# A change to a kernel

A Trainium2 kernel in Tile for eight cores. Each change is traced through the code before it is run; then its result is given, and at the end why.

## The inputs

From the reference program:

~~~python
D_MODEL = 1024
BATCH = 1
SEQ = 1024
DEPTH = 1
SSM_EXPAND = 2
SSM_D_INNER = SSM_EXPAND * D_MODEL
SSM_HEAD_DIM = 64
SSM_HEADS = SSM_D_INNER // SSM_HEAD_DIM
SSM_GROUPS = 4
SSM_HEADS_PER_GROUP = SSM_HEADS // SSM_GROUPS
SSM_D_STATE = 128
SSM_CONV = 4
SSM_CHUNK = 128
SSM_BC_DIM = SSM_GROUPS * SSM_D_STATE
SSM_CONV_DIM = SSM_D_INNER + 2 * SSM_BC_DIM
SSM_NORM_GROUP = SSM_D_INNER // SSM_GROUPS
SSM_DT_MIN = 0.001
SSM_DT_MAX = 0.1
LRU_WIDTH = 1280
LRU_BLOCKS = 10
LRU_BLOCK = LRU_WIDTH // LRU_BLOCKS
LRU_CONV = 4
LRU_C = 8.0
FFN_HIDDEN = -(-8 * D_MODEL // (3 * 256)) * 256
RMS_EPS = 1e-6
N_GATES = 2 * D_MODEL
IN_PROJ_DIM = N_GATES + SSM_D_INNER + SSM_CONV_DIM + SSM_HEADS + 2 * LRU_WIDTH
IN_SPLITS = (
    N_GATES,
    N_GATES + SSM_D_INNER,
    N_GATES + SSM_D_INNER + SSM_CONV_DIM,
    N_GATES + SSM_D_INNER + SSM_CONV_DIM + SSM_HEADS,
    N_GATES + SSM_D_INNER + SSM_CONV_DIM + SSM_HEADS + LRU_WIDTH,
)
~~~

The reference program's inputs, by name, type and shape, before any split over the cores:

~~~text
x: bfloat16 [1, 1024, 1024]
norm1_w: bfloat16 [1, 1024]
w_in: bfloat16 [1, 1024, 9760]
b_branch_gate: bfloat16 [1, 2048]
ssm_conv_w: bfloat16 [1, 4, 3072]
ssm_conv_b: bfloat16 [1, 3072]
ssm_dt_bias: bfloat16 [1, 32]
ssm_a_log: bfloat16 [1, 32]
ssm_d: bfloat16 [1, 32]
ssm_norm_w: bfloat16 [1, 2048]
w_out_ssm: bfloat16 [1, 2048, 1024]
lru_conv_w: bfloat16 [1, 4, 1280]
lru_conv_b: bfloat16 [1, 1280]
lru_w_r: bfloat16 [1, 10, 128, 128]
lru_b_r: bfloat16 [1, 1280]
lru_w_i: bfloat16 [1, 10, 128, 128]
lru_b_i: bfloat16 [1, 1280]
lru_lambda: bfloat16 [1, 1280]
w_out_lru: bfloat16 [1, 1280, 1024]
w_out: bfloat16 [1, 1024, 1024]
norm2_w: bfloat16 [1, 1024]
w_ffn_in: bfloat16 [1, 1024, 5632]
w_ffn_out: bfloat16 [1, 2816, 1024]
norm_f_w: bfloat16 [1024]
~~~

## The kernel

This version passes the check below.

~~~python
from concourse import mybir
import concourse.bass as bass
from concourse.kernels.custom_comms.mesh import (
    tile_mesh_allgather_device,
    tile_mesh_alltoall_device,
)
from concourse.libnrt import PhysicalAddress, logical_to_physical_core_id
from concourse.replica_groups import get_dma_mask_from_physical
AF = mybir.ActivationFunctionType
ALU = mybir.AluOpType
ET = mybir.EngineType
BF = mybir.dt.bfloat16
F32 = mybir.dt.float32
EPS = 1e-6
GROUPS = [list(range(8))]
KB = 1024
def input_shard_spec():
    return {"x": (None, ("core_a", "core_b", "hbm"), None)}
def kernel(tc, ins, outs):
    nc = tc.nc
    pid = nc.partition_id()
    with tc.sbuf_pool(name="cst", bufs=1) as cst_p, tc.sbuf_pool(name="mem", bufs=1) as mem, \
            tc.psum_pool(name="psb", bufs=3) as psb_p, tc.psum_pool(name="pss", bufs=2) as pss_p:
        with tc.manual_schedule(engines={ET.PE, ET.Activation, ET.DVE, ET.SP, ET.Pool}):
            body(tc, nc, pid, ins, outs, cst_p, mem, psb_p, pss_p)
def body(tc, nc, pid, ins, outs, cst_p, mem, psb_p, pss_p):
    grp = pid // 2
    quad = pid // 4
    out = outs[0]
    V, S, G, T, SY = nc.vector, nc.scalar, nc.gpsimd, nc.tensor, nc.sync
    def big(name):
        return psb_p.tile([128, 1024], F32, name=name, tag="big")
    def sm(shape, dt, name):
        return pss_p.tile(shape, dt, name=name, tag="sm")
    def at(off_kb, shape, dt, name):
        return mem.tile(shape, dt, name=name, offset=int(off_kb * KB))
    def cst(shape, dt, name):
        return cst_p.tile(shape, dt, name=name)
    xown = cst([128, 1024], BF, "xown")
    SY.dma_start(out=xown[:], in_=ins["x"][0])
    srow = cst([32, 128], BF, "srow")
    SY.dma_start(out=srow[24:32, :], in_=ins["norm1_w"][0].rearrange("(r c) -> r c", c=128))
    wv = ins["w_in"][0].rearrange("(k p) n -> p k n", p=128)
    wdt = cst([128, 8, 4], BF, "wdt")
    def load_w(w, off, n):
        SY.dma_start(out=w[:], in_=wv[:, :, bass.ds(off, n)])
    lx_o = [pid * 128, quad * 128 + 1024]
    wB = at(92, [128, 8, 128], BF, "wB")
    wC = at(94, [128, 8, 128], BF, "wC")
    wX = at(96, [128, 8, 256], BF, "wX")
    wZ = at(100, [128, 8, 256], BF, "wZ")
    wLX = [at(104 + 2 * b, [128, 8, 128], BF, "wLX%d" % b) for b in range(2)]
    wLY = [at(108 + 2 * b, [128, 8, 128], BF, "wLY%d" % b) for b in range(2)]
    wG = [at(112 + 2 * b, [128, 8, 128], BF, "wG%d" % b) for b in range(2)]
    SY.dma_start(out=srow[0:16, :], in_=ins["ssm_norm_w"][0].rearrange("(r c) -> r c", c=128))
    SY.dma_start(out=srow[16:24, :], in_=ins["norm2_w"][0].rearrange("(r c) -> r c", c=128))
    load_w(wB, grp * 128 + 6144, 128)
    SY.dma_start(out=wdt[:], in_=wv[:, :, bass.ds(pid * 4 + 7168, 4)])
    load_w(wC, grp * 128 + 6656, 128)
    S.preload_act_table_set("natural_log_exp_and_others")
    ones_f = cst([128, 128], F32, "ones_f")
    V.memset(ones_f[:], 1.0)
    ident_f = cst([128, 128], F32, "ident_f")
    G.affine_select(out=ident_f[:], in_=ones_f[:], pattern=[[-1, 128]], compare_op=ALU.is_equal,
                    fill=0.0, base=0, channel_multiplier=1)
    tri_f = cst([128, 128], F32, "tri_f")
    G.affine_select(out=tri_f[:], in_=ones_f[:], pattern=[[1, 128]], compare_op=ALU.is_ge,
                    fill=0.0, base=0, channel_multiplier=-1)
    prow = cst([128, 128], BF, "prow")
    V.memset(prow[:], 0.0)
    eps_c = cst([128, 1], F32, "eps_c")
    V.memset(eps_c[:], EPS)
    nhalf = cst([128, 4], F32, "nhalf")
    V.memset(nhalf[:], -0.5)
    ident = cst([128, 128], BF, "ident")
    V.tensor_copy(ident[:], ident_f[:])
    cw, cb = ins["ssm_conv_w"][0], ins["ssm_conv_b"]
    lw = ins["lru_conv_w"][0]
    for q in range(2):
        S.dma_start(out=prow[4 * q:4 * q + 4, :], in_=cw[:, bass.ds(pid * 256 + 128 * q, 128)])
    for q in range(2):
        S.dma_start(out=prow[8 + 4 * q:12 + 4 * q, :], in_=cw[:, bass.ds(grp * 128 + 2048 + 512 * q, 128)])
    hs = at(116, [128, 8, 128], BF, "hs")
    jk = at(118, [128, 1024], BF, "jk")
    ss = cst([128, 2], F32, "ss")
    rs = cst([128, 1], F32, "rs")
    S.activation(jk[:, 0:512], xown[:, 0:512], AF.Square, accum_out=ss[:, 0:1])
    V.scalar_tensor_tensor(jk[:, 512:1024], xown[:, 512:1024], 1.0, xown[:, 512:1024], op0=ALU.mult, op1=ALU.mult,
                           accum_out=ss[:, 1:2])
    V.tensor_tensor(rs[:], ss[:, 0:1], ss[:, 1:2], op=ALU.add)
    S.activation(rs[:], rs[:], AF.Ln, scale=1.0 / 1024, bias=eps_c[:])
    S.activation(rs[:], rs[:], AF.Exp, scale=-0.5)
    pt2 = sm([128, 32], BF, "pt2")
    T.transpose(pt2[:], srow[:], ident[0:32, 0:32])
    scol = cst([128, 32], F32, "scol")
    V.tensor_copy(scol[:, 24:32], pt2[:, 24:32])
    xn = at(120, [128, 1024], BF, "xn")
    for hf in range(2):
        V.tensor_scalar(xn[:, 512 * hf:512 * hf + 512], xown[:, 512 * hf:512 * hf + 512], rs[:], None, op0=ALU.mult)
    hT = [at(76 + 4 * i, [128, 8, 2, 128], BF, "hT%d" % i) for i in range(4)]
    for i in range(2):
        pT = sm([128, 4, 128], BF, "pT")
        for kk in range(4):
            k = 4 * i + kk
            T.transpose(pT[:, kk, :], xn[:, 128 * k:128 * k + 128], ident[:])
        V.tensor_tensor(hs[:, 4 * i:4 * i + 4, :], pT[:], scol[:, 24 + 4 * i:28 + 4 * i].unsqueeze(2).to_broadcast([128, 4, 128]),
                        op=ALU.mult)
    with tc.collective(replica_groups=GROUPS, shared_outs=[h_[:] for h_ in hT], sems=4) as cc:
        for i in range(4):
            cc.remote_dma_broadcast_einops(hT[i][:].rearrange("p r k t -> p r (k t)"),
                                           hs[:, 2 * i:2 * i + 2, :].rearrange("p k t -> p (k t)"),
                                           remote_sem=cc.sems[i], repeat="R p f -> S p R f")
        for i in range(4):
            cc.wait_inc(cc.sems[i], 16, acquire=[hT[i][:]])
    dtb = cst([128, 4], BF, "dtb")
    alog = cst([128, 4], BF, "alog")
    G.dma_start(out=dtb[:], in_=ins["ssm_dt_bias"][0, bass.ds(pid * 4, 4)].partition_broadcast(128))
    G.dma_start(out=alog[:], in_=ins["ssm_a_log"][0, bass.ds(pid * 4, 4)].partition_broadcast(128))
    S.dma_start(out=prow[16:18, :], in_=cb[0, bass.ds(pid * 256, 256)].rearrange("(q c) -> q c", c=128))
    S.dma_start(out=prow[18:20, :], in_=cb[0].rearrange("(g c) -> g c", c=512)[4:6, bass.ds(grp * 128, 128)])
    for i, nm in enumerate(("lru_conv_b", "lru_b_r", "lru_b_i", "lru_lambda")):
        G.dma_start(out=prow[32 + 10 * i:42 + 10 * i, :], in_=ins[nm][0].rearrange("(r c) -> r c", c=128))
    G.dma_start(out=prow[72:112, :], in_=lw.rearrange("k (r c) -> (k r) c", c=128))
    G.dma_start(out=prow[20:22, :], in_=ins["b_branch_gate"][0].rearrange("(b c) -> b c", b=2)[:, bass.ds(pid * 128, 128)])
    dsk = cst([128, 2], BF, "dsk")
    for q in range(2):
        for hh in range(2):
            G.dma_start(out=dsk[64 * hh:64 * hh + 64, q:q + 1],
                        in_=ins["ssm_d"][0, bass.ds(pid * 4 + 2 * q + hh, 1)].partition_broadcast(64))
    nf_b = cst([128, 1024], BF, "nf_b")
    V.tensor_copy(wX[:, 0, 0:1], hT[1][:, 0, 0, 0:1])
    load_w(wX, pid * 256 + 4096, 256)
    load_w(wZ, pid * 256 + 2048, 256)
    for b in range(2):
        load_w(wLX[b], lx_o[b] + 7200, 128)
    wr = cst([128, 4, 128], BF, "wr")
    for b in range(2):
        row = pid if b == 0 else quad + 8
        for m, nm in enumerate(("lru_w_r", "lru_w_i")):
            SY.dma_start(out=wr[:, 2 * b + m, :], in_=ins[nm][0, bass.ds(row, 1)].rearrange("h i j -> i (h j)"))
    for b in range(2):
        load_w(wLY[b], lx_o[b] + 8480, 128)
    for b in range(2):
        load_w(wG[b], pid * 128 + 1024 * b, 128)
    hl = cst([128, 128], BF, "hl")
    V.memset(hl[:], 0.0)
    ub = [at(182 + 2.0625 * i, [128, 1028], BF, "ub%d" % i) for i in range(2)]
    for u in ub:
        V.memset(u[:, 0:4], 0.0)
    i2 = cst([128, 32], BF, "i2")
    V.memset(i2[:], 0.0)
    V.tensor_tensor(i2[0:64, :], ident_f[0:64, 0:32], ident_f[0:64, 32:64], op=ALU.add)
    ni2 = cst([128, 32], BF, "ni2")
    V.tensor_scalar(ni2[:], i2[:], -1.0, None, op0=ALU.mult)
    ones = cst([128, 128], BF, "ones")
    V.tensor_copy(ones[:], ones_f[:])
    negmask = cst([128, 128], BF, "negmask")
    V.tensor_scalar(negmask[:], tri_f[:], 1.0, 1e30, op0=ALU.subtract, op1=ALU.mult)
    def proj_k(ps, w, j, ks, hfs=(0, 1)):
        for hf in hfs:
            o = ps[:, 512 * hf:512 * hf + 512].rearrange("p (r t) -> p r t", r=4)
            for k in ks:
                T.matmul(o, w[:, k, 128 * j:128 * j + 128], hT[k // 2][:, 4 * hf:4 * hf + 4, k % 2, :], start=(k == 0), stop=(k == 7))
    def proj(w, j, name):
        ps = big(name)
        proj_k(ps, w, j, range(8))
        return ps
    pB = big("pB")
    pC = big("pC")
    for i in range(4):
        proj_k(pB, wB, 0, (2 * i, 2 * i + 1))
        if i < 3:
            proj_k(pC, wC, 0, (2 * i, 2 * i + 1))
    pdt = sm([128, 8, 4], F32, "pdt")
    for c in range(8):
        for k in range(8):
            T.matmul(pdt[:, c, :], hT[k // 2][:, c, k % 2, :], wdt[:, k, :], start=(k == 0), stop=(k == 7))
    aexp = cst([128, 4], F32, "aexp")
    S.activation(aexp[:], alog[:], AF.Exp)
    proj_k(pC, wC, 0, (6, 7))
    pX0 = big("pX0")
    proj_k(pX0, wX, 0, range(8), (0,))
    pt = sm([128, 128], BF, "pt")
    T.transpose(pt[:], prow[:], ident[:])
    pcol = cst([128, 128], F32, "pcol")
    lcol = cst([128, 2, 8], F32, "lcol")
    dt = cst([128, 8, 4], F32, "dt")
    x1 = cst([128, 8, 4], F32, "x1")
    e1 = cst([128, 8, 4], F32, "e1")
    V.tensor_tensor(x1[:], pdt[:], dtb[:].unsqueeze(1).to_broadcast([128, 8, 4]), op=ALU.add)
    V.tensor_scalar(e1[:], x1[:], -1.0, None, op0=ALU.mult)
    V.tensor_tensor(e1[:], e1[:], x1[:], op=ALU.min)
    S.activation(e1[:], e1[:], AF.Exp)
    S.activation(e1[:], e1[:], AF.Ln, bias=1.0)
    V.tensor_copy(pcol[:], pt[:])
    ws = at(24, [128, 16, 1024], BF, "ws")
    wl = at(56, [128, 10, 1024], BF, "wl")
    wsv = ins["w_out_ssm"][0].rearrange("(k p) n -> p k n", p=128)
    V.tensor_copy(ws[:, 0, 0:1], pcol[:, 0:1])
    for i in range(2):
        SY.dma_start(out=ws[:, 8 * i:8 * i + 8], in_=wsv[:, 8 * i:8 * i + 8])
    SY.dma_start(out=wl[:], in_=ins["w_out_lru"][0].rearrange("(k p) n -> p k n", p=128))
    SY.dma_start(out=nf_b[:], in_=ins["norm_f_w"][:].partition_broadcast(128))
    pl_ = pcol[:, 32:112].rearrange("p (i b) -> p i b", b=10)
    for b in range(2):
        V.tensor_copy(lcol[:, b, :].unsqueeze(2), pl_[:, :, bass.ds(pid if b == 0 else quad + 8, 1)])
    nl = cst([128, 2], F32, "nl")
    V.tensor_scalar(nl[:], lcol[:, :, 3], -1.0, None, op0=ALU.mult)
    nab = cst([128, 2], F32, "nab")
    V.tensor_tensor(nab[:], nl[:], lcol[:, :, 3], op=ALU.min)
    V.scalar_tensor_tensor(dt[:], x1[:], 0.0, e1[:], op0=ALU.max, op1=ALU.add)
    S.activation(nab[:], nab[:], AF.Exp)
    S.activation(nab[:], nab[:], AF.Ln, bias=1.0)
    dA = cst([128, 8, 4], F32, "dA")
    V.scalar_tensor_tensor(dA[:], dt[:], -1.0, aexp[:].unsqueeze(1).to_broadcast([128, 8, 4]), op0=ALU.mult, op1=ALU.mult)
    pcs = sm([128, 2, 32], F32, "pcs")
    dA2 = dA[:].rearrange("p c h -> p (c h)")
    proj_k(pX0, wX, 0, range(8), (1,))
    T.matmul(pcs[:, 0, :], tri_f[:], dA2, start=True, stop=True)
    T.matmul(pcs[:, 1, :], ones_f[:], dA2, start=True, stop=True)
    csb = cst([128, 2, 32], F32, "csb")
    V.tensor_copy(csb[:], pcs[:])
    V.tensor_copy(hl[:, 0:32], csb[:, 0, :])
    V.tensor_tensor(hl[:, 32:64], csb[:, 0, :], hl[:, 0:32], op=ALU.subtract)
    dec = cst([128, 32], F32, "dec")
    V.tensor_tensor(dec[:], csb[:, 1, :], csb[:, 0, :], op=ALU.subtract)
    S.activation(dec[:], dec[:], AF.Exp)
    cd = cst([128, 8, 4], F32, "cd")
    S.activation(cd[:].rearrange("p c h -> p (c h)"), csb[:, 1, :], AF.Exp)
    S.preload_act_table_set("silu_and_others")
    def late_params():
        V.tensor_copy(scol[:, 0:24], pt3[:, 0:24])
        V.scalar_tensor_tensor(ch[:], nl[:], 0.0, nab[:], op0=ALU.max, op1=ALU.add)
        V.tensor_scalar(ch[:], ch[:], 4.0, None, op0=ALU.mult)
        V.tensor_scalar(nch[:], ch[:], -1.0, None, op0=ALU.mult)
        V.tensor_scalar(hb[:], lcol[:, :, 1:3], 0.5, None, op0=ALU.mult)
        V.tensor_scalar(hg[:], pcol[:, 20:22], 0.5, None, op0=ALU.mult)
        V.tensor_copy(dsk_f[:], dsk[:])
    dtd = cst([128, 8, 4], F32, "dtd")
    ch = cst([128, 2], F32, "ch")
    nch = cst([128, 2], F32, "nch")
    hb = cst([128, 2, 2], F32, "hb")
    hg = cst([128, 2], F32, "hg")
    dsk_f = cst([128, 2], F32, "dsk_f")
    csr = cst([128, 128], BF, "csr")
    cnt = [0]
    accs = [at(186.25 + 2 * i, [128, 1024], BF, "acc%d" % i) for i in range(2)]
    pp = [at(132 + 2 * i, [128, 1024], BF, "pp%d" % i) for i in range(3)]
    def evict(ps, w3, bc):
        n_ = cnt[0] % 2
        cnt[0] += 1
        S.copy(ub[n_][:, 4:1028], ps[:])
        S.activation(accs[n_][:], ps[:], AF.Identity, scale=w3, bias=bc)
        return ub[n_], accs[n_]
    def conv(ua, wcol, dst):
        u, acc = ua
        for t in range(3):
            V.tensor_scalar(pp[t][:], u[:, t + 1:t + 1025], wcol(t), None, op0=ALU.mult)
        V.tensor_tensor(pp[0][:], pp[0][:], pp[1][:], op=ALU.add)
        V.tensor_tensor(acc[:], acc[:], pp[2][:], op=ALU.add)
        V.tensor_tensor(acc[:] if dst is None else dst, pp[0][:], acc[:], op=ALU.add)
        return acc
    def scol_(i):
        return lambda t: pcol[:, 4 * i + t:4 * i + t + 1]
    def lcol_(b):
        return lambda t: lcol[:, b, 4 + t:5 + t]
    def evict_s(ps, i):
        return evict(ps, pcol[:, 4 * i + 3:4 * i + 4], pcol[:, 16 + (i if i < 2 else i):17 + i])
    def evict_l(ps, b):
        return evict(ps, lcol[:, b, 7:8], lcol[:, b, 0:1])
    Bs = at(154, [128, 1024], BF, "Bs")
    Cs = at(156, [128, 1024], BF, "Cs")
    xs = at(158, [128, 2, 1024], BF, "xs")
    zs = at(162, [128, 2, 1024], BF, "zs")
    cbm = at(166, [128, 1024], BF, "cbm")
    bt = at(168, [128, 8, 128], BF, "bt")
    xdt = at(170, [128, 8, 256], BF, "xdt")
    xde = at(174, [128, 8, 256], BF, "xde")
    st = at(178, [128, 8, 256], BF, "st")
    uB = evict_s(pB, 2)
    uC = evict_s(pC, 3)
    a = conv(uB, scol_(2), None)
    S.activation(Bs[:], a[:], AF.Silu)
    pr = sm([128, 128], BF, "pr")
    T.transpose(pr[:], hl[:], ident[:])
    pt3 = sm([128, 32], BF, "pt3")
    T.transpose(pt3[:], srow[:], ident[0:32, 0:32])
    V.tensor_copy(csr[:], pr[:])
    V.tensor_tensor(dtd[:], dt[:], dec[:].rearrange("p (c h) -> p c h", h=4), op=ALU.mult)
    a = conv(uC, scol_(3), None)
    uX0 = evict_s(pX0, 0)
    S.activation(Cs[:], a[:], AF.Silu)
    pX1 = proj(wX, 1, "pX1")
    late_params()
    a = conv(uX0, scol_(0), None)
    uX1 = evict_s(pX1, 1)
    S.activation(xs[:, 0, :], a[:], AF.Silu)
    pZ0 = proj(wZ, 0, "pZ0")
    a = conv(uX1, scol_(1), None)
    S.activation(zs[:, 0, :], pZ0[:], AF.Silu)
    S.activation(xs[:, 1, :], a[:], AF.Silu)
    pcb = big("pcb")
    pbt = sm([128, 8, 128], BF, "pbt")
    for c in range(8):
        sl = slice(128 * c, 128 * c + 128)
        T.matmul(pcb[:, sl], Bs[:, sl], Cs[:, sl], start=True, stop=True)
        T.transpose(pbt[:, c, :], Bs[:, sl], ident[:])
    V.tensor_copy(bt[:], pbt[:])
    pZ1 = proj(wZ, 1, "pZ1")
    S.copy(cbm[:], pcb[:])
    S.activation(zs[:, 1, :], pZ1[:], AF.Silu)
    S.preload_act_table_set("exp_and_others")
    Eh = [at(138 + 2 * h, [128, 1024], BF, "E%d" % h) for h in range(4)]
    Lh = [at(146 + 2 * h, [128, 1024], BF, "L%d" % h) for h in range(4)]
    def decay_mm(h):
        pe = big("pe")
        for c in range(8):
            j = 4 * c + h
            sl = slice(128 * c, 128 * c + 128)
            T.matmul(pe[:, sl], i2[:, j:j + 1].to_broadcast([128, 128]), csr[:], start=True, stop=True)
        pl = big("pl")
        for c in range(8):
            j = 4 * c + h
            sl = slice(128 * c, 128 * c + 128)
            T.matmul(pl[:, sl], i2[:, j:j + 1].to_broadcast([128, 128]), csr[:], start=True, stop=False)
            T.matmul(pl[:, sl], csr[:], ni2[:, j:j + 1].to_broadcast([128, 128]), start=False, stop=False)
            T.matmul(pl[:, sl], ident[:], negmask[:], start=False, stop=True)
        S.activation(Eh[h][:], pe[:], AF.Exp)
        S.activation(Lh[h][:], pl[:], AF.Exp)
        G.tensor_tensor(Eh[h][:], Eh[h][:], Cs[:], op=ALU.mult)
    def xt(g):
        pxt = sm([128, 4, 256], BF, "pxt")
        for c in range(4):
            for q in range(2):
                T.transpose(pxt[:, c, 128 * q:128 * q + 128], xs[:, q, 128 * (4 * g + c):128 * (4 * g + c) + 128], ident[:])
        pv = pxt[:].rearrange("p c (h e) -> p (c h) e", h=4)
        gs = slice(4 * g, 4 * g + 4)
        for dst, sc in ((xde, dtd), (xdt, dt)):
            V.tensor_tensor(dst[:, gs, :].rearrange("p c (h e) -> p (c h) e", h=4), pv,
                            sc[:, gs, :].rearrange("p c h -> p (c h)").unsqueeze(2).to_broadcast([128, 16, 64]), op=ALU.mult)
    us = [at(190.25 + 2 * b, [128, 1024], BF, "lu%d" % b) for b in range(2)]
    def states(q):
        p_ = big("pst")
        for c in range(7):
            T.matmul(p_[:, 128 * c:128 * c + 128], bt[:, c, :], xde[:, c, 128 * q:128 * q + 128], start=True, stop=True)
        return p_
    def recur(q, p_):
        V.tensor_copy(st[:, 1, 128 * q:128 * q + 128], p_[:, 0:128])
        for c in range(1, 7):
            for hh in range(2):
                h = 2 * q + hh
                o = 64 * h
                V.scalar_tensor_tensor(st[:, c + 1, o:o + 64], st[:, c, o:o + 64], cd[:, c, h:h + 1],
                                       p_[:, 128 * c + 64 * hh:128 * c + 64 * hh + 64], op0=ALU.mult, op1=ALU.add)
    def lmul(h):
        V.tensor_tensor(Lh[h][:], Lh[h][:], cbm[:], op=ALU.mult)
    xt(0)
    xt(1)
    decay_mm(0)
    decay_mm(1)
    ps0 = states(0)
    recur(0, ps0)
    lmul(0)
    lmul(1)
    pL0 = proj(wLX[0], 0, "pL0")
    uL0 = evict_l(pL0, 0)
    decay_mm(2)
    ps1 = states(1)
    recur(1, ps1)
    conv(uL0, lcol_(0), us[0][:])
    lmul(2)
    decay_mm(3)
    lmul(3)
    pL1 = proj(wLX[1], 0, "pL1")
    uL1 = evict_l(pL1, 1)
    sndS = at(0, [128, 8, 2, 128], BF, "sndS")
    rcvS = at(4, [128, 8, 2, 128], BF, "rcvS")
    sndL = at(8, [128, 8, 2, 128], BF, "sndL")
    rcvL = at(12, [128, 8, 2, 128], BF, "rcvL")
    sndG = at(16, [128, 8, 2, 128], BF, "sndG")
    rcvG = at(20, [128, 8, 2, 128], BF, "rcvG")
    def a2a(rcv, snd):
        tile_mesh_alltoall_device(tc, rcv[:].rearrange("p r a t -> p r (a t)"), snd[:].rearrange("p r a t -> p r (a t)"),
                                  replica_groups=GROUPS)
    def lru_gates(b):
        pg = []
        for m in range(2):
            p_ = big("pri")
            for hf in range(2):
                T.matmul(p_[:, 512 * hf:512 * hf + 512], wr[:, 2 * b + m, :], us[b][:, 512 * hf:512 * hf + 512], start=True, stop=True)
            pg.append(p_)
        thr = at(116, [128, 1024], F32, "thr%d" % b)
        thi = at([120, 92][b], [128, 1024], BF, "thi%d" % b)
        tt = at([122, 94][b], [128, 1024], BF, "tt%d" % b)
        aa = at([124, 96][b], [128, 1024], F32, "at%d" % b)
        S.activation(thr[:], pg[0][:], AF.Tanh, scale=0.5, bias=hb[:, b, 0:1])
        S.activation(thi[:], pg[1][:], AF.Tanh, scale=0.5, bias=hb[:, b, 1:2])
        S.activation(tt[:], thr[:], AF.Tanh, scale=ch[:, b:b + 1], bias=ch[:, b:b + 1])
        S.activation(aa[:], thr[:], AF.Exp, scale=nch[:, b:b + 1], bias=nch[:, b:b + 1])
        return thi, tt, aa
    def lru_v(b, thi, tt, aa):
        v = at([128, 100][b], [128, 1024], F32, "v%d" % b)
        V.tensor_tensor(v[:], aa[:], aa[:], op=ALU.mult)
        V.scalar_tensor_tensor(v[:], v[:], 1.0, tt[:], op0=ALU.add, op1=ALU.mult)
        V.scalar_tensor_tensor(thi[:], thi[:], 1.0, us[b][:], op0=ALU.add, op1=ALU.mult)
        return v
    def ydiag(q):
        py = big("py")
        for c in range(8):
            sl = slice(128 * c, 128 * c + 128)
            for hh in range(2):
                h = 2 * q + hh
                T.matmul(py[64 * hh:64 * hh + 64, sl], xdt[:, c, 64 * h:64 * h + 64], Lh[h][:, sl],
                         start=True, stop=(c == 0))
            if c > 0:
                for hh in range(2):
                    h = 2 * q + hh
                    T.matmul(py[64 * hh:64 * hh + 64, sl], st[:, c, 64 * h:64 * h + 64], Eh[h][:, sl],
                             start=False, stop=True)
        V.scalar_tensor_tensor(xs[:, q, :], xs[:, q, :], dsk_f[:, q:q + 1], py[:], op0=ALU.mult, op1=ALU.add)
        V.tensor_tensor(sndS[:, :, q, :], xs[:, q, :].rearrange("p (s t) -> p s t", s=8),
                        zs[:, q, :].rearrange("p (s t) -> p s t", s=8), op=ALU.mult)
    ydiag(0)
    ydiag(1)
    a2a(rcvS, sndS)
    wo = at(138, [128, 8, 1024], BF, "wo")
    G.tensor_copy(wo[:, 0, 0:1], rcvS[:, 0, 0, 0:1])
    yw = at(186, [128, 16, 128], BF, "yw")
    g0 = lru_gates(0)
    conv(uL1, lcol_(1), us[1][:])
    G.tensor_tensor(yw[:], rcvS[:].rearrange("p r a t -> p (r a) t"),
                    scol[:, 0:16].unsqueeze(2).to_broadcast([128, 16, 128]), op=ALU.mult)
    sqr = at(182, [128, 4, 4, 128], BF, "sqr")
    rv = rcvS[:].rearrange("p (g r) a t -> p g (r a) t", g=4)
    V.tensor_tensor(sqr[:], rv, rv, op=ALU.mult)
    pG0 = proj(wG[0], 0, "pG0")
    S.activation(sndG[:, :, 0, :], pG0[:].rearrange("p (s t) -> p s t", s=8), AF.Tanh, scale=0.5, bias=hg[:, 0:1])
    v0 = lru_v(0, *g0)
    pssq = sm([128, 4, 128], F32, "pssq")
    for kk in range(4):
        T.matmul(pssq[:], ones[:], sqr[:, :, kk, :], start=(kk == 0), stop=(kk == 3))
    pG1 = proj(wG[1], 0, "pG1")
    S.activation(sndG[:, :, 1, :], pG1[:].rearrange("p (s t) -> p s t", s=8), AF.Tanh, scale=0.5, bias=hg[:, 1:2])
    a2a(rcvG, sndG)
    fw, fo = [], []
    slots = [154 + 4 * i for i in range(7)] + [116 + 4 * i for i in range(5)] + [76 + 4 * i for i in range(10)] + \
        [56 + 4 * i for i in range(5)] + [24 + 4 * i for i in range(8)]
    for j in range(11):
        a = at(slots[3 * j], [128, 8, 256], BF, "fwg%d" % j)
        b = at(slots[3 * j + 1], [128, 8, 256], BF, "fwu%d" % j)
        c = at(slots[3 * j + 2], [128, 2, 1024], BF, "fwo%d" % j)
        fw.append((a, b))
        fo.append(c)
        if j == 0:
            G.tensor_copy(b[:, 0, 0:1], rcvG[:, 0, 0, 0:1])
    g1 = lru_gates(1)
    rg = at(190, [128, 4, 128], F32, "rg")
    S.preload_act_table_set("natural_log_exp_and_others")
    S.activation(rg[:], pssq[:], AF.Ln, scale=1.0 / 512, bias=eps_c[:])
    rgb = at(192, [128, 4, 128], BF, "rgb")
    S.activation(rgb[:], rg[:], AF.Exp, scale=-0.5)
    pLY0 = proj(wLY[0], 0, "pLY0")
    v1 = lru_v(1, *g1)
    sq0 = at(132, [128, 1024], BF, "sq0")
    S.activation(sq0[:], v0[:], AF.Sqrt, scale=0.25)
    sq1 = at(104, [128, 1024], BF, "sq1")
    S.activation(sq1[:], v1[:], AF.Sqrt, scale=0.25)
    pLY1 = proj(wLY[1], 0, "pLY1")
    ge0 = at(134, [128, 1024], BF, "ge0")
    S.activation(ge0[:], pLY0[:], AF.Gelu_apprx_tanh)
    ge1 = at(136, [128, 1024], BF, "ge1")
    S.activation(ge1[:], pLY1[:], AF.Gelu_apprx_tanh)
    S.preload_act_table_set("silu_and_others")
    for b, (g, sq, ge) in enumerate(((g0, sq0, ge0), (g1, sq1, ge1))):
        thi, tt, aa = g
        V.tensor_tensor(thi[:], thi[:], sq[:], op=ALU.mult)
        V.tensor_tensor_scan(tt[:], aa[:], thi[:], 0.0, op0=ALU.mult, op1=ALU.add)
        V.tensor_tensor(sndL[:, :, b, :], tt[:].rearrange("p (s t) -> p s t", s=8),
                        ge[:].rearrange("p (s t) -> p s t", s=8), op=ALU.mult)
        if b == 0:
            for g_ in range(4):
                V.tensor_tensor(yw[:, 4 * g_:4 * g_ + 4, :], yw[:, 4 * g_:4 * g_ + 4, :],
                                rgb[:, g_:g_ + 1, :].to_broadcast([128, 4, 128]), op=ALU.mult)
    a2a(rcvL, sndL)
    G.tensor_copy(fo[1][:, 0, 0:1], rcvL[:, 0, 0, 0:1])
    SY.dma_start(out=wo[:], in_=ins["w_out"][0].rearrange("(k p) n -> p k n", p=128))
    wfi = ins["w_ffn_in"][0].rearrange("(k p) n -> p k n", p=128)
    wfo = ins["w_ffn_out"][0].rearrange("(k p) n -> p k n", p=128)
    for j in range(11):
        SY.dma_start(out=fw[j][0][:], in_=wfi[:, :, 256 * j:256 * j + 256])
        SY.dma_start(out=fw[j][1][:], in_=wfi[:, :, 2816 + 256 * j:2816 + 256 * j + 256])
        SY.dma_start(out=fo[j][:], in_=wfo[:, 2 * j:2 * j + 2, :])
    ossm = big("ossm")
    for t in range(8):
        for k in range(16):
            T.matmul(ossm[:, 128 * t:128 * t + 128], ws[:, k, 128 * t:128 * t + 128], yw[:, k, :], start=(k == 0), stop=(k == 15))
    t2 = at(194, [128, 8, 128], BF, "t2")
    V.scalar_tensor_tensor(t2[:], rcvG[:, :, 0, :], 1.0, ossm[:].rearrange("p (t k) -> p t k", t=8), op0=ALU.add, op1=ALU.mult)
    olru = big("olru")
    lr_src = [(i, 0) for i in range(8)] + [(0, 1), (4, 1)]
    for t in range(8):
        for k in range(10):
            rr, aa = lr_src[k]
            T.matmul(olru[:, 128 * t:128 * t + 128], wl[:, k, 128 * t:128 * t + 128], rcvL[:, rr, aa, :], start=(k == 0), stop=(k == 9))
    t1 = at(8, [128, 8, 128], BF, "t1")
    ph = big("ph")
    for hf in range(2):
        ts_ = slice(4 * hf, 4 * hf + 4)
        V.scalar_tensor_tensor(t1[:, ts_, :], rcvG[:, ts_, 1, :], 1.0, olru[:, 512 * hf:512 * hf + 512].rearrange("p (t k) -> p t k", t=4),
                               op0=ALU.add, op1=ALU.mult)
        V.tensor_tensor(t2[:, ts_, :], t2[:, ts_, :], t1[:, ts_, :], op=ALU.add)
    for hf in range(2):
        for k in range(8):
            T.matmul(ph[:, 512 * hf:512 * hf + 512], t2[:, k, :], wo[:, k, 512 * hf:512 * hf + 512], start=(k == 0), stop=(k == 7))
    h1 = at(0, [128, 1024], F32, "h1")
    hn = at(8, [128, 1024], BF, "hn")
    hnT = at(10, [128, 8, 128], BF, "hnT")
    h2 = at(16, [128, 1024], F32, "h2")
    ob = at(22, [128, 4, 256], BF, "ob")
    def rms(src, junk, name):
        s_ = cst([128, 2], F32, name + "s")
        for hf in range(2):
            S.activation(junk[:, 512 * hf:512 * hf + 512], src[:, 512 * hf:512 * hf + 512], AF.Square, accum_out=s_[:, hf:hf + 1])
        m_ = cst([128, 1], F32, name + "m")
        V.tensor_tensor(m_[:], s_[:, 0:1], s_[:, 1:2], op=ALU.add)
        V.tensor_scalar(m_[:], m_[:], 1.0 / 1024, EPS, op0=ALU.mult, op1=ALU.add)
        r_ = cst([128, 1], F32, name + "r")
        G.tensor_tensor(r_[:], m_[:], nhalf[:, 0:1], op=ALU.pow)
        return r_
    for hf in range(2):
        hs = slice(512 * hf, 512 * hf + 512)
        V.scalar_tensor_tensor(h1[:, hs], ph[:, hs], 0.5, xown[:, hs], op0=ALU.mult, op1=ALU.add)
    r2 = rms(h1, hn, "n2")
    for hf in range(2):
        V.tensor_scalar(hn[:, 512 * hf:512 * hf + 512], h1[:, 512 * hf:512 * hf + 512], r2[:], None, op0=ALU.mult)
        pT = sm([128, 4, 128], BF, "pT2")
        for kk in range(4):
            k = 4 * hf + kk
            T.transpose(pT[:, kk, :], hn[:, 128 * k:128 * k + 128], ident[:])
        V.tensor_tensor(hnT[:, 4 * hf:4 * hf + 4, :], pT[:], scol[:, 16 + 4 * hf:20 + 4 * hf].unsqueeze(2).to_broadcast([128, 4, 128]),
                        op=ALU.mult)
    po = big("po")
    acts = [None] * 11
    def ffn_in(j):
        pf = sm([128, 4, 128], F32, "pf")
        for m in range(4):
            wt = fw[j][m // 2]
            for k in range(8):
                T.matmul(pf[:, m, :], wt[:, k, 128 * (m % 2):128 * (m % 2) + 128], hnT[:, k, :], start=(k == 0), stop=(k == 7))
        sg = at(20 + 0.5 * (j % 2), [128, 2, 128], BF, "sg")
        S.activation(sg[:], pf[:, 0:2, :], AF.Silu)
        ac = at(21 + 0.5 * (j % 2), [128, 2, 128], BF, "ac")
        V.tensor_tensor(ac[:], sg[:], pf[:, 2:4, :], op=ALU.mult)
        acts[j] = ac
    def ffn_out(j):
        for hf in range(2):
            for m in range(2):
                T.matmul(po[:, 512 * hf:512 * hf + 512], acts[j][:, m, :], fo[j][:, m, 512 * hf:512 * hf + 512],
                         start=(j == 0 and m == 0), stop=(j == 10 and m == 1))
    oall = [at(138 + 4 * q, [128, 8, 256], BF, "oall%d" % q) for q in range(4)]
    ffn_in(0)
    for j in range(1, 11):
        ffn_in(j)
        if j == 4:
            for q in range(4):
                V.memset(oall[q][:], 0.0)
        ffn_out(j - 1)
    ffn_out(10)
    for hf in range(2):
        hs = slice(512 * hf, 512 * hf + 512)
        V.tensor_tensor(h2[:, hs], po[:, hs], h1[:, hs], op=ALU.add)
    r3 = rms(h2, hn, "n3")
    for q in range(4):
        V.scalar_tensor_tensor(ob[:, q, :], h2[:, 256 * q:256 * q + 256], r3[:], nf_b[:, 256 * q:256 * q + 256], op0=ALU.mult, op1=ALU.mult)
    with tc.collective(replica_groups=GROUPS, shared_outs=[o_[:] for o_ in oall], sems=4) as cc:
        for arm in tc.SwitchCoreId([ET.Pool], n=128):
            me = arm.logical % 8
            node = arm.node_id_4
            phys = [logical_to_physical_core_id(arm.logical - me + r, node) for r in range(8)]
            root = PhysicalAddress.from_phys(phys[0], node_id=node)
            if me == 0:
                total = sum(bin(get_dma_mask_from_physical(phys[r], phys[0])).count("1") for r in range(1, 8))
                cc.wait_entry_barrier(synchronizes=[])
                for q in range(4):
                    cc.wait_inc(cc.sems[q], total, acquire=[oall[q][:]])
            else:
                for q in range(4):
                    cc.remote_dma(oall[q][:, me, :], ob[:, q, :], remote_sem=cc.sems[q], pid=root.pnc, routing_id=root.rid,
                                  dma_engine_mask=get_dma_mask_from_physical(phys[me], phys[0]))
    SY.dma_start(out=out[0, 0:128, :], in_=ob[:].rearrange("p q d -> p (q d)"))
    ov = out[0, 128:1024, :].rearrange("(r p) d -> p r d", p=128)
    for q in range(4):
        SY.dma_start(out=ov[:, :, 256 * q:256 * q + 256], in_=oall[q][:, 1:8, :])
~~~

## The check

Each version is built for the chip and then run in the instruction-level simulator with its race detector on. The run must end, and the outputs must be finite and agree with the reference within bounds. A version can fail by a data race, a semaphore race, a deadlock, NaN or inf, wrong values, a read of memory that it has not written, or a refusal by the build. The simulator fills memory that was never written with NaN and refuses most reads of bytes that still belong to an earlier tile. Tile gives a tile its slot at its first write; tiles of one tag take their slots in the order in which the code first writes them, while other ready work may be reordered; a deadlock over slots is found when the kernel is built.

## Change 1, to the kernel above

~~~diff
--- before.py
+++ after.py
@@ -90,6 +90,11 @@
     V.tensor_tensor(rs[:], ss[:, 0:1], ss[:, 1:2], op=ALU.add)
     S.activation(rs[:], rs[:], AF.Ln, scale=1.0 / 1024, bias=eps_c[:])
     S.activation(rs[:], rs[:], AF.Exp, scale=-0.5)
+    def keep_warm(n):
+        pw = big("pw")
+        for _ in range(n):
+            T.matmul(pw[:, 0:512], ident[:], xown[:, 0:512], start=True, stop=True)
+    keep_warm(2)
     pt2 = sm([128, 32], BF, "pt2")
     T.transpose(pt2[:], srow[:], ident[0:32, 0:32])
     scol = cst([128, 32], F32, "scol")
@@ -105,6 +110,7 @@
             T.transpose(pT[:, kk, :], xn[:, 128 * k:128 * k + 128], ident[:])
         V.tensor_tensor(hs[:, 4 * i:4 * i + 4, :], pT[:], scol[:, 24 + 4 * i:28 + 4 * i].unsqueeze(2).to_broadcast([128, 4, 128]),
                         op=ALU.mult)
+    keep_warm(7)
     with tc.collective(replica_groups=GROUPS, shared_outs=[h_[:] for h_ in hT], sems=4) as cc:
         for i in range(4):
             cc.remote_dma_broadcast_einops(hT[i][:].rearrange("p r k t -> p r (k t)"),
@@ -171,78 +177,6 @@
         proj_k(pB, wB, 0, (2 * i, 2 * i + 1))
         if i < 3:
             proj_k(pC, wC, 0, (2 * i, 2 * i + 1))
-    pdt = sm([128, 8, 4], F32, "pdt")
-    for c in range(8):
-        for k in range(8):
-            T.matmul(pdt[:, c, :], hT[k // 2][:, c, k % 2, :], wdt[:, k, :], start=(k == 0), stop=(k == 7))
-    aexp = cst([128, 4], F32, "aexp")
-    S.activation(aexp[:], alog[:], AF.Exp)
-    proj_k(pC, wC, 0, (6, 7))
-    pX0 = big("pX0")
-    proj_k(pX0, wX, 0, range(8), (0,))
-    pt = sm([128, 128], BF, "pt")
-    T.transpose(pt[:], prow[:], ident[:])
-    pcol = cst([128, 128], F32, "pcol")
-    lcol = cst([128, 2, 8], F32, "lcol")
-    dt = cst([128, 8, 4], F32, "dt")
-    x1 = cst([128, 8, 4], F32, "x1")
-    e1 = cst([128, 8, 4], F32, "e1")
-    V.tensor_tensor(x1[:], pdt[:], dtb[:].unsqueeze(1).to_broadcast([128, 8, 4]), op=ALU.add)
-    V.tensor_scalar(e1[:], x1[:], -1.0, None, op0=ALU.mult)
-    V.tensor_tensor(e1[:], e1[:], x1[:], op=ALU.min)
-    S.activation(e1[:], e1[:], AF.Exp)
-    S.activation(e1[:], e1[:], AF.Ln, bias=1.0)
-    V.tensor_copy(pcol[:], pt[:])
-    ws = at(24, [128, 16, 1024], BF, "ws")
-    wl = at(56, [128, 10, 1024], BF, "wl")
-    wsv = ins["w_out_ssm"][0].rearrange("(k p) n -> p k n", p=128)
-    V.tensor_copy(ws[:, 0, 0:1], pcol[:, 0:1])
-    for i in range(2):
-        SY.dma_start(out=ws[:, 8 * i:8 * i + 8], in_=wsv[:, 8 * i:8 * i + 8])
-    SY.dma_start(out=wl[:], in_=ins["w_out_lru"][0].rearrange("(k p) n -> p k n", p=128))
-    SY.dma_start(out=nf_b[:], in_=ins["norm_f_w"][:].partition_broadcast(128))
-    pl_ = pcol[:, 32:112].rearrange("p (i b) -> p i b", b=10)
-    for b in range(2):
-        V.tensor_copy(lcol[:, b, :].unsqueeze(2), pl_[:, :, bass.ds(pid if b == 0 else quad + 8, 1)])
-    nl = cst([128, 2], F32, "nl")
-    V.tensor_scalar(nl[:], lcol[:, :, 3], -1.0, None, op0=ALU.mult)
-    nab = cst([128, 2], F32, "nab")
-    V.tensor_tensor(nab[:], nl[:], lcol[:, :, 3], op=ALU.min)
-    V.scalar_tensor_tensor(dt[:], x1[:], 0.0, e1[:], op0=ALU.max, op1=ALU.add)
-    S.activation(nab[:], nab[:], AF.Exp)
-    S.activation(nab[:], nab[:], AF.Ln, bias=1.0)
-    dA = cst([128, 8, 4], F32, "dA")
-    V.scalar_tensor_tensor(dA[:], dt[:], -1.0, aexp[:].unsqueeze(1).to_broadcast([128, 8, 4]), op0=ALU.mult, op1=ALU.mult)
-    pcs = sm([128, 2, 32], F32, "pcs")
-    dA2 = dA[:].rearrange("p c h -> p (c h)")
-    proj_k(pX0, wX, 0, range(8), (1,))
-    T.matmul(pcs[:, 0, :], tri_f[:], dA2, start=True, stop=True)
-    T.matmul(pcs[:, 1, :], ones_f[:], dA2, start=True, stop=True)
-    csb = cst([128, 2, 32], F32, "csb")
-    V.tensor_copy(csb[:], pcs[:])
-    V.tensor_copy(hl[:, 0:32], csb[:, 0, :])
-    V.tensor_tensor(hl[:, 32:64], csb[:, 0, :], hl[:, 0:32], op=ALU.subtract)
-    dec = cst([128, 32], F32, "dec")
-    V.tensor_tensor(dec[:], csb[:, 1, :], csb[:, 0, :], op=ALU.subtract)
-    S.activation(dec[:], dec[:], AF.Exp)
-    cd = cst([128, 8, 4], F32, "cd")
-    S.activation(cd[:].rearrange("p c h -> p (c h)"), csb[:, 1, :], AF.Exp)
-    S.preload_act_table_set("silu_and_others")
-    def late_params():
-        V.tensor_copy(scol[:, 0:24], pt3[:, 0:24])
-        V.scalar_tensor_tensor(ch[:], nl[:], 0.0, nab[:], op0=ALU.max, op1=ALU.add)
-        V.tensor_scalar(ch[:], ch[:], 4.0, None, op0=ALU.mult)
-        V.tensor_scalar(nch[:], ch[:], -1.0, None, op0=ALU.mult)
-        V.tensor_scalar(hb[:], lcol[:, :, 1:3], 0.5, None, op0=ALU.mult)
-        V.tensor_scalar(hg[:], pcol[:, 20:22], 0.5, None, op0=ALU.mult)
-        V.tensor_copy(dsk_f[:], dsk[:])
-    dtd = cst([128, 8, 4], F32, "dtd")
-    ch = cst([128, 2], F32, "ch")
-    nch = cst([128, 2], F32, "nch")
-    hb = cst([128, 2, 2], F32, "hb")
-    hg = cst([128, 2], F32, "hg")
-    dsk_f = cst([128, 2], F32, "dsk_f")
-    csr = cst([128, 128], BF, "csr")
     cnt = [0]
     accs = [at(186.25 + 2 * i, [128, 1024], BF, "acc%d" % i) for i in range(2)]
     pp = [at(132 + 2 * i, [128, 1024], BF, "pp%d" % i) for i in range(3)]
@@ -277,8 +211,80 @@
     xdt = at(170, [128, 8, 256], BF, "xdt")
     xde = at(174, [128, 8, 256], BF, "xde")
     st = at(178, [128, 8, 256], BF, "st")
+    proj_k(pC, wC, 0, (6, 7))
+    pt = sm([128, 128], BF, "pt")
+    T.transpose(pt[:], prow[:], ident[:])
+    pcol = cst([128, 128], F32, "pcol")
+    lcol = cst([128, 2, 8], F32, "lcol")
+    V.tensor_copy(pcol[:], pt[:])
+    pdt = sm([128, 8, 4], F32, "pdt")
+    for c in range(8):
+        for k in range(8):
+            T.matmul(pdt[:, c, :], hT[k // 2][:, c, k % 2, :], wdt[:, k, :], start=(k == 0), stop=(k == 7))
+    aexp = cst([128, 4], F32, "aexp")
+    S.activation(aexp[:], alog[:], AF.Exp)
     uB = evict_s(pB, 2)
     uC = evict_s(pC, 3)
+    pX0 = big("pX0")
+    proj_k(pX0, wX, 0, range(8), (0,))
+    dt = cst([128, 8, 4], F32, "dt")
+    x1 = cst([128, 8, 4], F32, "x1")
+    e1 = cst([128, 8, 4], F32, "e1")
+    V.tensor_tensor(x1[:], pdt[:], dtb[:].unsqueeze(1).to_broadcast([128, 8, 4]), op=ALU.add)
+    V.tensor_scalar(e1[:], x1[:], -1.0, None, op0=ALU.mult)
+    V.tensor_tensor(e1[:], e1[:], x1[:], op=ALU.min)
+    pl_ = pcol[:, 32:112].rearrange("p (i b) -> p i b", b=10)
+    for b in range(2):
+        V.tensor_copy(lcol[:, b, :].unsqueeze(2), pl_[:, :, bass.ds(pid if b == 0 else quad + 8, 1)])
+    nl = cst([128, 2], F32, "nl")
+    V.tensor_scalar(nl[:], lcol[:, :, 3], -1.0, None, op0=ALU.mult)
+    nab = cst([128, 2], F32, "nab")
+    V.tensor_tensor(nab[:], nl[:], lcol[:, :, 3], op=ALU.min)
+    S.activation(e1[:], e1[:], AF.Exp)
+    S.activation(e1[:], e1[:], AF.Ln, bias=1.0)
+    S.activation(nab[:], nab[:], AF.Exp)
+    S.activation(nab[:], nab[:], AF.Ln, bias=1.0)
+    ws = at(24, [128, 16, 1024], BF, "ws")
+    wl = at(56, [128, 10, 1024], BF, "wl")
+    V.tensor_copy(ws[:, 0, 0:1], pcol[:, 0:1])
+    wsv = ins["w_out_ssm"][0].rearrange("(k p) n -> p k n", p=128)
+    for i in range(2):
+        SY.dma_start(out=ws[:, 8 * i:8 * i + 8], in_=wsv[:, 8 * i:8 * i + 8])
+    SY.dma_start(out=wl[:], in_=ins["w_out_lru"][0].rearrange("(k p) n -> p k n", p=128))
+    SY.dma_start(out=nf_b[:], in_=ins["norm_f_w"][:].partition_broadcast(128))
+    V.scalar_tensor_tensor(dt[:], x1[:], 0.0, e1[:], op0=ALU.max, op1=ALU.add)
+    dA = cst([128, 8, 4], F32, "dA")
+    V.scalar_tensor_tensor(dA[:], dt[:], -1.0, aexp[:].unsqueeze(1).to_broadcast([128, 8, 4]), op0=ALU.mult, op1=ALU.mult)
+    pcs = sm([128, 2, 32], F32, "pcs")
+    dA2 = dA[:].rearrange("p c h -> p (c h)")
+    proj_k(pX0, wX, 0, range(8), (1,))
+    T.matmul(pcs[:, 0, :], tri_f[:], dA2, start=True, stop=True)
+    T.matmul(pcs[:, 1, :], ones_f[:], dA2, start=True, stop=True)
+    csb = cst([128, 2, 32], F32, "csb")
+    V.tensor_copy(csb[:], pcs[:])
+    V.tensor_copy(hl[:, 0:32], csb[:, 0, :])
+    V.tensor_tensor(hl[:, 32:64], csb[:, 0, :], hl[:, 0:32], op=ALU.subtract)
+    dec = cst([128, 32], F32, "dec")
+    V.tensor_tensor(dec[:], csb[:, 1, :], csb[:, 0, :], op=ALU.subtract)
+    S.activation(dec[:], dec[:], AF.Exp)
+    cd = cst([128, 8, 4], F32, "cd")
+    S.activation(cd[:].rearrange("p c h -> p (c h)"), csb[:, 1, :], AF.Exp)
+    S.preload_act_table_set("silu_and_others")
+    def late_params():
+        V.tensor_copy(scol[:, 0:24], pt3[:, 0:24])
+        V.scalar_tensor_tensor(ch[:], nl[:], 0.0, nab[:], op0=ALU.max, op1=ALU.add)
+        V.tensor_scalar(ch[:], ch[:], 4.0, None, op0=ALU.mult)
+        V.tensor_scalar(nch[:], ch[:], -1.0, None, op0=ALU.mult)
+        V.tensor_scalar(hb[:], lcol[:, :, 1:3], 0.5, None, op0=ALU.mult)
+        V.tensor_scalar(hg[:], pcol[:, 20:22], 0.5, None, op0=ALU.mult)
+        V.tensor_copy(dsk_f[:], dsk[:])
+    dtd = cst([128, 8, 4], F32, "dtd")
+    ch = cst([128, 2], F32, "ch")
+    nch = cst([128, 2], F32, "nch")
+    hb = cst([128, 2, 2], F32, "hb")
+    hg = cst([128, 2], F32, "hg")
+    dsk_f = cst([128, 2], F32, "dsk_f")
+    csr = cst([128, 128], BF, "csr")
     a = conv(uB, scol_(2), None)
     S.activation(Bs[:], a[:], AF.Silu)
     pr = sm([128, 128], BF, "pr")
@@ -396,12 +402,18 @@
         S.activation(thr[:], pg[0][:], AF.Tanh, scale=0.5, bias=hb[:, b, 0:1])
         S.activation(thi[:], pg[1][:], AF.Tanh, scale=0.5, bias=hb[:, b, 1:2])
         S.activation(tt[:], thr[:], AF.Tanh, scale=ch[:, b:b + 1], bias=ch[:, b:b + 1])
-        S.activation(aa[:], thr[:], AF.Exp, scale=nch[:, b:b + 1], bias=nch[:, b:b + 1])
-        return thi, tt, aa
-    def lru_v(b, thi, tt, aa):
+        def ea():
+            S.activation(aa[:], thr[:], AF.Exp, scale=nch[:, b:b + 1], bias=nch[:, b:b + 1])
+        if b == 0:
+            ea()
+            return thi, tt, aa
+        return thi, tt, aa, ea
+    def lru_v(b, thi, tt, aa, mid=None):
         v = at([128, 100][b], [128, 1024], F32, "v%d" % b)
         V.tensor_tensor(v[:], aa[:], aa[:], op=ALU.mult)
         V.scalar_tensor_tensor(v[:], v[:], 1.0, tt[:], op0=ALU.add, op1=ALU.mult)
+        if mid is not None:
+            mid()
         V.scalar_tensor_tensor(thi[:], thi[:], 1.0, us[b][:], op0=ALU.add, op1=ALU.mult)
         return v
     def ydiag(q):
@@ -439,6 +451,7 @@
     pssq = sm([128, 4, 128], F32, "pssq")
     for kk in range(4):
         T.matmul(pssq[:], ones[:], sqr[:, :, kk, :], start=(kk == 0), stop=(kk == 3))
+    *g1, ea1 = lru_gates(1)
     pG1 = proj(wG[1], 0, "pG1")
     S.activation(sndG[:, :, 1, :], pG1[:].rearrange("p (s t) -> p s t", s=8), AF.Tanh, scale=0.5, bias=hg[:, 1:2])
     a2a(rcvG, sndG)
@@ -453,14 +466,18 @@
         fo.append(c)
         if j == 0:
             G.tensor_copy(b[:, 0, 0:1], rcvG[:, 0, 0, 0:1])
-    g1 = lru_gates(1)
-    rg = at(190, [128, 4, 128], F32, "rg")
+    rg = at(116, [128, 4, 128], F32, "rg")
     S.preload_act_table_set("natural_log_exp_and_others")
+    ea1()
     S.activation(rg[:], pssq[:], AF.Ln, scale=1.0 / 512, bias=eps_c[:])
-    rgb = at(192, [128, 4, 128], BF, "rgb")
+    rgb = at(137, [128, 4, 128], BF, "rgb")
     S.activation(rgb[:], rg[:], AF.Exp, scale=-0.5)
     pLY0 = proj(wLY[0], 0, "pLY0")
-    v1 = lru_v(1, *g1)
+    def yw_scale():
+        for g_ in range(4):
+            V.tensor_tensor(yw[:, 4 * g_:4 * g_ + 4, :], yw[:, 4 * g_:4 * g_ + 4, :],
+                            rgb[:, g_:g_ + 1, :].to_broadcast([128, 4, 128]), op=ALU.mult)
+    v1 = lru_v(1, *g1, mid=yw_scale)
     sq0 = at(132, [128, 1024], BF, "sq0")
     S.activation(sq0[:], v0[:], AF.Sqrt, scale=0.25)
     sq1 = at(104, [128, 1024], BF, "sq1")
@@ -477,10 +494,6 @@
         V.tensor_tensor_scan(tt[:], aa[:], thi[:], 0.0, op0=ALU.mult, op1=ALU.add)
         V.tensor_tensor(sndL[:, :, b, :], tt[:].rearrange("p (s t) -> p s t", s=8),
                         ge[:].rearrange("p (s t) -> p s t", s=8), op=ALU.mult)
-        if b == 0:
-            for g_ in range(4):
-                V.tensor_tensor(yw[:, 4 * g_:4 * g_ + 4, :], yw[:, 4 * g_:4 * g_ + 4, :],
-                                rgb[:, g_:g_ + 1, :].to_broadcast([128, 4, 128]), op=ALU.mult)
     a2a(rcvL, sndL)
     G.tensor_copy(fo[1][:, 0, 0:1], rcvL[:, 0, 0, 0:1])
     SY.dma_start(out=wo[:], in_=ins["w_out"][0].rearrange("(k p) n -> p k n", p=128))
@@ -509,9 +522,11 @@
         V.scalar_tensor_tensor(t1[:, ts_, :], rcvG[:, ts_, 1, :], 1.0, olru[:, 512 * hf:512 * hf + 512].rearrange("p (t k) -> p t k", t=4),
                                op0=ALU.add, op1=ALU.mult)
         V.tensor_tensor(t2[:, ts_, :], t2[:, ts_, :], t1[:, ts_, :], op=ALU.add)
-    for hf in range(2):
-        for k in range(8):
-            T.matmul(ph[:, 512 * hf:512 * hf + 512], t2[:, k, :], wo[:, k, 512 * hf:512 * hf + 512], start=(k == 0), stop=(k == 7))
+    for kk in range(2):
+        for hf in range(2):
+            for k in range(4 * kk, 4 * kk + 4):
+                T.matmul(ph[:, 512 * hf:512 * hf + 512], t2[:, k, :], wo[:, k, 512 * hf:512 * hf + 512], start=(k == 0), stop=(k == 7))
+    keep_warm(8)
     h1 = at(0, [128, 1024], F32, "h1")
     hn = at(8, [128, 1024], BF, "hn")
     hnT = at(10, [128, 8, 128], BF, "hnT")
@@ -533,6 +548,7 @@
     r2 = rms(h1, hn, "n2")
     for hf in range(2):
         V.tensor_scalar(hn[:, 512 * hf:512 * hf + 512], h1[:, 512 * hf:512 * hf + 512], r2[:], None, op0=ALU.mult)
+    for hf in range(2):
         pT = sm([128, 4, 128], BF, "pT2")
         for kk in range(4):
             k = 4 * hf + kk
~~~

### Trace

1. Hunks in order.
 - `keep_warm(n)` is new: tag "big", tile `pw`, n matmuls reading `ident` and `xown`. It is called with 2, 7 and (later) 8.
 - The dt/pcol/ws block moves below the `Bs`..`st` tiles. `pt`/`pcol` now precede `pdt`, and `uB`/`uC` evictions precede `pX0`.
 - `lru_gates(1)` returns an extra closure `ea`; `lru_v` takes `mid`.
 - `lru_gates(1)` moves before `pG1`.
 - `rg` goes from 190 to 116 and `rgb` from 192 to 137; the yw scaling moves into `yw_scale`.
 - The `ph` loop is split by `kk`.
 - The `hn` scaling loop is separated from the transposes.

2. `keep_warm` operands. `ident` is written by `V.tensor_copy(ident[:], ident_f[:])` and `xown` by the first DMA, both above the first call. Both are bf16 in SBUF. The output `pw[:, 0:512]` is fp32, 2 KiB, exactly one bank. A "big" tile is 4096 bytes, so 3 × 2 banks plus 2 "sm" banks make 8 banks; nothing grows. `start=True, stop=True` on each leaves no group open, and all writers of `pw` are on TensorE, whose matmuls complete in program order by the Trainium skill's TensorE page.

3. Does an unread `pw` hold a slot for ever? Its only accessors are its matmuls, so its release depends on those alone. First writes under "big" run pw, pw, pB, pC, pX0, pX1: slots 0, 1, 2, 0, 1, 2. pC and pX0 reuse slots whose only users were PE matmuls. pX1 takes pB's slot, freed by `uB`. No wait points forward.

4. Names in the moved block. `evict_s` reads `pcol`; `V.tensor_copy(pcol[:], pt[:])` now stands before `uB = evict_s(pB, 2)`. `pt` transposes `prow`, whose DMAs and memset are all above. `lcol` is filled before its first reader (`nl`). `ch`, `hb`, `hg`, `dsk_f` are bound before `late_params()` is called, and `pt3` is too. `csr` and `dtd` are bound before `V.tensor_copy(csr[:], pr[:])`. `hl`'s memset is earlier.

5. Is there a cycle among PE, ACT and DVE there?
 - PE: pC(6,7), pt, pdt, pX0 half 0, pX0 half 1, pcs.
 - DVE: pcol, x1, e1, lcol, nab, ws anchor, dt, dA, csb.
 - ACT: aexp, uB's two, uC's two, Exp/Ln of e1, Exp/Ln of nab, dec, cd.
 uB needs pcol (first on DVE here) and pB. dt on DVE needs e1's Ln, which needs only DVE work above it. pcs needs dA. dec needs csb. Each arrow points upward in the text.
 The "sm" tiles: pt2 0, pT 1, pT 0, pt 1, pdt 0, pcs 1 (after the pcol copy), pr 0 (after x1), pt3 1 (after csb). All those readers precede.

6. `ub` and `accs`. The eviction count stays uB 0, uC 1, uX0 0, and uX0 is still after `conv(uB...)` in the text, so it rewrites ub0 and acc0 after their readers. The left four columns of each `ub` are still the memset zeros.

7. Activation functions. e1 and nab use Exp and Ln before the silu preload; evictions use copy and Identity, filler functions in every set. `ea1()` runs after the `natural_log_exp_and_others` preload, which has exp.

8. `lru_gates(1)` earlier. It reads `us[1]`, written by `conv(uL1, lcol_(1), us[1][:])` on DVE above it, and `hb`, `ch`. "Big" order becomes pri, pri, pG0, pri, pri, pG1, pLY0. pri(1,0) takes pri(0,0)'s slot, freed by thr0's Tanh; pri(1,1) takes pri(0,1)'s, freed by thi0; pG1 takes pG0's, freed by the sndG Tanh; pLY0 takes pri(1,0)'s. ACT issues those in that same order. thr1 at 116 follows thr0's last reader, the immediate `ea()` for b == 0. thi1 92, tt1 94, aa1 96–100 lie on wB, wC, wX, whose matmuls are long past. `*g1, ea1` makes a list of three, which both `lru_v(1, *g1, ...)` and `thi, tt, aa = g` accept.

9. `rg` at 116–118 lies on thr1 (116–120). Would the first write of `rg` wait on a later ACT reader and lock the queue? thr1's last accessor is inside `ea1()`, and `ea1()` stands before the Ln that writes `rg`. It closes. fwu2 also sits at 116 (slots[7]), but its first write is the SY DMA in the later j loop, after `rg`'s reader.

10. `rgb` at 137–138: 4 × 128 × 2 = 1024 bytes. Beneath it is pp2 (136–138), last used by `conv(uL1)`, earlier on DVE. `wo` starts at 138. Above it in time is ge1 (136–138), a true overlap. ge1's Gelu must wait for `yw_scale`, the last reader of `rgb`. That runs inside `lru_v(1)` on DVE, needing only the `rgb` Exp, which ACT issues before sq0, sq1, ge0 and ge1. sq1 already needs v1 from that region, written before `mid()`. So DVE waits for ACT's early work and ACT for DVE's; no loop forms.
 fo3 (slots[11], 132–136) does not reach 137.

11. `yw_scale` itself: yw is written by the Pool product from `rcvS`, which waits on the first exchange, issued far above. pssq needs sqr, earlier on DVE. The scaling is one pass over g_ 0..3, and the old copy in the b loop is deleted, so it is applied once. yw's reader, `ossm`, is still later.
 Removing `rg`/`rgb` from 190–193 takes away their waits on us0 and us1; t2 at 194 overlaps us1 (192.25–194.25) by a quarter KiB. The reader of us1 is the `thi` product in `lru_v(1)`, before t2 on the same DVE queue, and the tile release covers it.

12. `ph` split: kk=0 runs hf0 k0–3, hf1 k0–3, then kk=1 runs k4–7 for each. Two groups are open at once, yet hf0 and hf1 are 512 fp32 columns each, so separate 2 KiB banks; the PSUM page of the Trainium skill limits the `first_mm` clear to one bank. start falls on k=0 and stop on k=7. Sums stay right.
 `keep_warm(8)` then takes ossm's slot, freed by t2, and `po` takes olru's, freed by t1. `ph` is untouched.

13. The `hn` loop split: both halves are written before either transpose; `hnT` columns and scol indices stay as they were. `r2` is unchanged.

14. Weighing: no step left a fault. The riskiest new access is `rgb` at 137 beneath ge1, closed by `yw_scale` standing before the ge1 Gelu; next is `rg` on thr1, closed by `ea1()` preceding the Ln. The forecast is that the version builds, runs to the end and agrees.

Verdict before the run: it passes the check (chance of passing: 90 in 100).

### Result

The version passed the check.

## Why change 1 passed

A near version deadlocked:

~~~text
concourse.bass_interp.DeadlockException: Deadlock detected!
Tile rg_1033 (needed by I-1036, InstActivation from kernel.py::472) is waiting for a slot of tag 'offset=198656 bytes=2048 bufs=1 align_bytes=32' of pool 'mem' (bufs=1); live tiles on the bytes of that tag's free slots: lu1_570.
If tiles on the same bytes must be live at the same time, give one of them other bytes, for example with offset= or a larger ring window.
Core 0, ins I-1038, InstActivation from kernel.py::474 deadlocked waiting for instruction I-1036, InstActivation from kernel.py::472 to complete in instruction I-1038
[cut]
~~~

From that version to this one:

~~~diff
--- before.py
+++ after.py
@@ -467,5 +467,5 @@
         if j == 0:
             G.tensor_copy(b[:, 0, 0:1], rcvG[:, 0, 0, 0:1])
-    rg = at(194, [128, 4, 128], F32, "rg")
+    rg = at(116, [128, 4, 128], F32, "rg")
     S.preload_act_table_set("natural_log_exp_and_others")
     ea1()
~~~

The easiest place to break is the new `mid=yw_scale` in `lru_v(1, ...)`. It puts the reads of `rgb` on DVE ahead of `V.scalar_tensor_tensor(thi[:], thi[:], 1.0, us[b][:], ...)`, the last reader of `us[1]` (tile "lu1"). So neither `rg` nor `rgb` may lie on lu1's bytes.

The near version had `rg = at(194, ...)`: 194 × 1024 = 198656, the offset in the message. lu1 starts at 192.25 KiB and holds 2048 bytes, so it ends at 198912 and shares 256 bytes with that `rg`. The message names the rest: `rg` needs a slot, lu1_570 is live on it, and I-1038 waits for I-1036, both InstActivation; counted from the hunk's header (`rg =` on line 469), line 472 is the `rg` Ln and line 474 the `rgb` Exp. The ring is Ln, lu1's release, the `thi` product behind `yw_scale` on DVE, `rgb`, Ln.

`rg = at(116, ...)` puts it on thr1, whose last reader is the Exp in `ea1()`, printed just before the Ln on the same engine. `rgb = at(137, ...)` lies on pp2, finished in `conv(uL1, ...)`. The rule, that a tile's first write waits for live tiles on its bytes, comes from the message. In the old kernel `rgb` at 192 did overlap lu1; the scaling then stood after `lru_v(1)`, which protected it.

On a chip. No chip run of this version is shown, and a pass in the simulator leaves that open.

The trace in hindsight. The forecast was right. Step 9 decided it: `rg` on thr1, with `ea1()` before the Ln. Step 10 closed the same risk for `rgb`. Step 11 saw that the waits on us0 and us1 went, but did not connect them with `mid`: kept there, `rgb` would wait on a DVE product that stands behind its own reader. That is the cycle the near version shows for `rg`.

A false statement, step 11: "The reader of us1 is the `thi` product". Four matmuls in `lru_gates(1)` (two `m` by two `hf`) read it too; the product is the last reader, so the conclusion stands. Two more say "only" wrongly. Step 5 has e1's Ln needing only DVE work, but x1 needs `pdt` from PE and the Ln queues on ACT behind uC, which needs `pC`. Step 10 has `yw_scale` needing only the `rgb` Exp, but it also reads `yw` from Pool and stands behind two v1 products that need `tt` and the Exp in `ea1()`. All of that is issued earlier in the text, so both conclusions stand.

The pass settles that the slot orders in steps 3, 5 and 8 do not deadlock the build, and for the simulator the split groups in step 12. No step rested on left-out lines.

To carry over. When a reader of a scratch tile is moved earlier on an in-order engine, list the tiles under that scratch tile's bytes and under the bytes of the scratch tiles it is computed from (here `rgb` and `rg`), and check that the last reader of each is issued before, not behind, the moved reader.
